# A change to a kernel

A Trainium2 kernel in raw Bass. Each change is traced through the code before it is run; then its result is given, and at the end why.

## The inputs

From the reference program:

~~~python
D_MODEL = 1024
BATCH = 1
SEQ = 256
DEPTH = 1
HEAD_DIM = 64
ATT_WIDTH = D_MODEL // 2
RWKV_WIDTH = D_MODEL - ATT_WIDTH
ATT_HEADS = ATT_WIDTH // HEAD_DIM
RWKV_HEADS = RWKV_WIDTH // HEAD_DIM
MIX_WIDTH = ATT_WIDTH + RWKV_WIDTH
DILATED_PATTERNS = ((128, 1), (512, 4), (2048, 16))
DECAY_LORA = 64
AAA_LORA = 64
GATE_LORA = 128
SHIFT_WIDTH = 3 * RWKV_WIDTH + DECAY_LORA + AAA_LORA + GATE_LORA
IN_WIDTH = 3 * ATT_WIDTH + SHIFT_WIDTH
PEER_N_KEYS = 128
PEER_N_EXPERTS = PEER_N_KEYS * PEER_N_KEYS
PEER_HEADS = 8
PEER_KEY_DIM = 256
PEER_TOPK = 16
PEER_TOKEN_BLOCK = 128
NORM_EPS = 1e-6
LNX_EPS = 64e-5
MASK_VALUE = -1e30
DEPTH_2 = 2
ROPE_THETA = 10000.0
GM_HEADS = D_MODEL // 2 // HEAD_DIM
GM_CHUNK = 128
NSA_HEADS = D_MODEL // 2 // HEAD_DIM
NSA_KV = NSA_HEADS // 4
NSA_HPG = NSA_HEADS // NSA_KV
CMP_LEN = 32
CMP_STRIDE = 16
SEL_BLOCK = 64
SEL_TOPN = 8
WINDOW = 512
Q_BLOCK = 128
POOL_WIDTH = D_MODEL // 2
POOL_WINDOWS = (2, 4, 8, 16)
S5_GROUP_CH = 16
def setup_inputs(seed=0):
    out = dict(first_inputs(seed))
    for name, value in second_inputs(seed + 1).items():
        if name != "x":
            out[name + "_2"] = value
    return out
def setup_inputs(seed=0):
    import zlib
    import numpy as np
    out = dict(_drawn_inputs(seed))
    spreads = {}
    factors = {'norm1_g': 2.911,
     'q_norm_g': 8.0,
     'k_norm_g': 8.0,
     'w_decay_up': 5.082,
     'k_k': 3.239,
     'lnx_g': 5.521,
     'lnx_b': 31.437,
     'norm2_g': 7.29}
    for name, (base, spread) in spreads.items():
        noise = np.random.default_rng([zlib.crc32(name.encode()), seed]).standard_normal(out[name].shape)
        drawn = base * np.exp(spread * noise) if base else spread * noise
        out[name] = __import__('jax').numpy.asarray(drawn.astype(out[name].dtype))
    for name, factor in factors.items():
        out[name] = (out[name] * factor).astype(out[name].dtype)
    return out
~~~

## The kernel

This version passes the check below. Parts that the changes do not touch are left out, as marked.

~~~python
from collections import namedtuple
from contextlib import ExitStack, contextmanager
import numpy as np
import concourse.bass as bass
from concourse import mybir
F32 = mybir.dt.float32
F32R = mybir.dt.float32r
U32 = mybir.dt.uint32
ACT = mybir.ActivationFunctionType
ALU = mybir.AluOpType
AXX = mybir.AxisListType.X
P = 128
# ... lines 13 to 16 left out
HD = 64
NH = 8
# ... lines 19 to 48 left out
HALF = P // 2
LEVELS = (2, 4, 8, 16, 32)
# ... lines 51 to 54 left out
def constant_matrices():
# ... lines 56 to 61 left out
    for x in range(2):
        mine = slice(x * HD, (x + 1) * HD)
# ... lines 64 to 73 left out
    for d in range(2):
# ... lines 75 to 77 left out
        mine = slice(d * HALF, (d + 1) * HALF)
        after = (j > i) if d == 0 else (j < i)
# ... lines 80 to 103 left out
def build(nc, A):
    with ExitStack() as ctx:
# ... lines 106 to 123 left out
        ps = ctx.enter_context(nc.psum_tensor("ps", [P, 8, 512], F32))
# ... lines 125 to 141 left out
        def stage(clear=()):
            mine, other = sets[stages[0] % 2], sets[1 - stages[0] % 2]
            again = stages[0] > 0
            stages[0] += 1
            with nc.Block() as block:
                if again:
                    @block.gpsimd
                    def _(pool):
                        pool.sem_clear(range(other[0].num, other[0].num + len(other)))
# ... lines 151 to 175 left out
        def product(out, tile, k, source, start, stop, turns=0, token_major=False, src=None):
# ... lines 177 to 179 left out
            for p, (a, b) in enumerate(((0, 0), (0, 1), (1, 0))):
                left, right = (source[b], w[a]) if token_major else (w[a], source[b])
                last = nc.tensor.matmul(out, left, right, start=(start and p == 0), stop=(stop and p == 2),
                                        skip_group_check=True)
            return last
        def product_both(out, tile, k, source, start, stop):
            n = split_no(tile) % PAIRS
            cols = slice(k * P, (k + 1) * P)
            nc.tensor.matmul(out, wh[:, n, cols], source.rearrange("p a t -> p (a t)"), start=start, stop=stop,
                             skip_group_check=True)
            return nc.tensor.matmul(out[:, 0:S], wl[:, n, cols], source[:, 0, :], start=False, stop=stop,
                                    skip_group_check=True)
        def split_high(act, src, gain, done):
            for k in range(KT):
                nc.scalar.activation(srch[:, k, :], src[:, k, :], ACT.Copy, scale=gain(k) if gain else 1.0
                                     ).then_inc(done, 1)
        def split_low(dve, src, gain, high_part, done):
            for k in range(KT):
                dve.wait_ge(high_part, k + 1)
                nc.vector.scalar_tensor_tensor(srcl[:, k, :], src[:, k, :], gain(k) if gain else 1.0,
                                               srch[:, k, :].bitcast(F32), ALU.mult, ALU.subtract).then_inc(done, 1)
# ... lines 201 to 204 left out
        def mean_square(pe, squared, summed, bank=7):
# ... lines 206 to 209 left out
        def sum_squares(pe, squared, begin, end):
            for k in range(begin, end):
                if squared:
                    pe.wait_ge(squared, k + 1)
                last = nc.tensor.matmul(ps[:, 7, 0:S], mat("ones"), sq[:, k, :], start=(k == 0), stop=(k == KT - 1),
                                        skip_group_check=True)
            return last
        def take_rstd(dve, summed, scaled, root, inverted, bank=7):
# ... lines 218 to 391 left out
        def projection(tmp, names, count, src, evacuate, tok_count=0, tok_evacuate=None, gain=None, copies=False, norm=None,
# ... lines 393 to 407 left out
                def bank(i):
# ... lines 409 to 421 left out
                def scalar(act):
# ... lines 423 to 455 left out
                    begin = tok_count
                    if not tok_count:
                        copy_low(0)
                        begin = 1
# ... lines 460 to 486 left out
                def tensor(pe):
# ... lines 488 to 491 left out
                    for i in range(tok_count):
# ... lines 493 to 495 left out
                        for k in range(KT // 2):
# ... lines 497 to 499 left out
                            for t in range(TT):
                                begins, ends = i % 2 == 0 and k == 0, i % 2 == 1 and k == KT // 2 - 1
# ... lines 502 to 516 left out
                    begin = tok_count
# ... lines 518 to 532 left out
                def vector(dve):
# ... lines 534 to 590 left out
                    begin = tok_count
                    if not tok_count:
                        out(0)
                        begin = 1
# ... lines 595 to 645 left out
        def feed_forward(tmp, names):
# ... lines 647 to 858 left out
            done, squares = counter(), [0]
# ... lines 860 to 961 left out
        def attention(pairs, out, tag, loads=None, given=None):
            NP = len(pairs)
            WIDE = max(sum(u["w"]) for u in pairs)
            ends = [p for p in range(NP) if p == NP - 1 or pairs[p + 1]["j"] != pairs[p]["j"]]
# ... lines 966 to 970 left out
            def blocks(u):
                at, found = 0, []
                for kt in range(len(u["v"][0])):
                    tokens = [t for t in range(TT) if u["w"][t] > kt * P]
# ... lines 975 to 977 left out
            with ExitStack() as tmp, stage() as (block, (scored, shifted, maxed, exped, probs_ready, turned, turned_back,
# ... lines 979 to 992 left out
                def _(pe):
# ... lines 994 to 1002 left out
                    def turn(p):
                        u = pairs[p]
                        pe.wait_ge(probs_ready, p + 1)
                        for x in range(2):
                            if p:
                                pe.wait_ge(turned_back, 2 * p - 1 + x)
                            for kt, tokens, n, at in blocks(u)[0]:
                                for m, t in enumerate(tokens):
                                    dst = ps[0:n, 4 + x, at + m * P:at + (m + 1) * P]
                                    begin = columns(u, t).start + kt * P
# ... lines 1013 to 1018 left out
                    def mix_in(p):
# ... lines 1020 to 1028 left out
                        for kt, tokens, n, at in blocks(u)[0]:
                            for x in range(2):
                                last = nc.tensor.matmul(ps[x * HD:(x + 1) * HD, 6 + group % 2, tokens[0] * P:S],
# ... lines 1032 to 1034 left out
                                                        skip_group_check=True)
# ... lines 1036 to 1044 left out
                def _(dve):
                    n = counter()
                    def shift(p):
# ... lines 1048 to 1064 left out
                        if small[p]:
                            dve.wait_ge(maxed, 2 * p + 2)
                            each = own.rearrange("p x (t n) -> p x t n", t=TT)
                            nc.vector.tensor_tensor(each, each, stat[:, p, 0].unsqueeze(3).broadcast_to(
# ... lines 1069 to 1071 left out
                    def weigh(p):
# ... lines 1073 to 1081 left out
                        if u.get("gate") is not None:
                            nc.vector.tensor_tensor(stat[:, p, 2], stat[:, p, 2], u["gate"], ALU.mult).then_inc(v, n.one())
                            settle()
                        if u["w"][0] == u["w"][1]:
                            each = own.rearrange("p x (t n) -> p x t n", t=TT)
                            nc.vector.tensor_tensor(each, each, stat[:, p, 2].unsqueeze(3).broadcast_to(
                                [P, 2, TT, u["w"][0]]), ALU.mult).then_inc(probs_ready, 1)
                        else:
                            for t in range(TT):
                                part = own[:, :, columns(u, t)]
                                nc.vector.tensor_tensor(part, part, stat[:, p, 2, :, t:t + 1].broadcast_to(
# ... lines 1093 to 1098 left out
                    def low_out(group):
                        low_of(pairs[ends[group]]["j"], ps[:, 6 + group % 2, 0:S])
                    for step in range(NP + 6):
# ... lines 1102 to 1105 left out
                        if given is not None:
                            if step < pairs[0]["j"]:
                                low_of(step, out[:, step, :])
                            if step >= 5 and step - 5 in ends:
                                low_out(ends.index(step - 5))
                @block.scalar
                def _(act):
# ... lines 1113 to 1134 left out
                    def copy_out(group):
                        act.wait_ge(mixed, ends[group] + 1)
                        if given is not None:
                            nc.scalar.activation(srch[:, pairs[ends[group]]["j"], :], ps[:, 6 + group % 2, 0:S], ACT.Copy
                                                 ).then_inc(handed_high, 1)
                            return
                        nc.scalar.activation(out[:, pairs[ends[group]]["j"], :], ps[:, 6 + group % 2, 0:S], ACT.Copy
                                             ).then_inc(out_copied, 1)
                    if given is not None:
                        for k in range(pairs[0]["j"]):
                            nc.scalar.activation(srch[:, k, :], out[:, k, :], ACT.Copy).then_inc(handed_high, 1)
                    for step in range(NP + 4):
# ... lines 1147 to 1150 left out
                        if step >= 4 and step - 4 in ends:
                            copy_out(ends.index(step - 4))
# ... lines 1153 to 1156 left out
        alpha, beta, kappa, rho = (sb(n, [P, 2, 4, S], where=wkv) for n in ("alpha", "beta", "kappa", "rho"))
# ... lines 1158 to 1162 left out
        def late_slot(i):
            slot = i % LATE_RING
            if i >= ADA_LATE - LATE_MORE:
                return rho[:, i - (ADA_LATE - LATE_MORE)].rearrange("p a t -> p (a t)")
            return (alpha, beta, kappa)[slot // 2][:, slot % 2].rearrange("p a t -> p (a t)")
# ... lines 1168 to 1180 left out
        bias = sb("bias", [P, NH, TT, S], where=attn)
        def load_bias(sp):
            sp.dma_start(mats[:, 1:, :], A["mats"][:, 1:, :]).then_inc(mats_in, 16)
            sp.dma_start(lora, A["lora_up"]).then_inc(lora_in, 16)
            for h in range(NH):
# ... lines 1186 to 1193 left out
        with ExitStack() as tmp, stage() as (block, (squared, summed, scaled, root, inverted, spread, c0_ready, c_ready,
# ... lines 1195 to 1202 left out
            def shifted(i):
                return rho[:, i // 4, i % 4, :] if i < 8 else shift_rest[:, i - 8, :]
            @block.sync
            def _(sp):
                for i in range(LATE_W_IN + LATE_RING, LATE_PREP):
                    late_load(sp, i)
                sp.wait_ge(table_in, 16 * NH)
# ... lines 1210 to 1254 left out
            def _(dve):
# ... lines 1256 to 1260 left out
                nc.vector.tensor_copy(c_wide[:, :, 0:1], cs[:, :].unsqueeze(2)).then_inc(c_ready, 1)
# ... lines 1262 to 1282 left out
                for b, name in enumerate(("q_norm_g", "k_norm_g")):
                    cols = slice(1024 * b, 1024 * b + 1024)
# ... lines 1285 to 1307 left out
        v_tok = vtok
# ... lines 1309 to 1315 left out
        ends = sb("ends", [P, 2, 4, 2], where=feat)
        with stage() as (block, (squashed, g_squashed, raised_w, raised_a, sig_w, sig_a, v, omka_ready, sq_ready, summed,
                                 kk_ready, kk_root, kk_inverted, spread, kk_scaled, kd_in, kb_ready, cum_done, exps,
                                 carry_in, late_copied, late_turned, mod_in, gated, g_done, bonus_sum, v_turned, v_copied,
                                 made, bk_turned, ends_in, *_)):
            DECAY = float(np.exp(-0.5))
# ... lines 1322 to 1335 left out
            def _(pe):
# ... lines 1337 to 1340 left out
                def decay_bias(d, c):
                    nc.tensor.matmul(ps[:, W_BANK[d] + c, :], mat("ones")[0:1, :],
                                     decay_row[0:1, 2 * d:2 * d + 2, :].rearrange(flat), start=True, stop=False,
                                     skip_group_check=True)
                def decay_product(d, c):
                    nc.tensor.matmul(ps[:, W_BANK[d] + c, :], zT[0:64, 20, c * P:(c + 1) * P], lora[0:64, d, :],
                                     start=False, stop=True, skip_group_check=True).then_inc(raised_w, 1)
# ... lines 1348 to 1353 left out
                def turn_chunk(bank, src, c):
                    for j in range(4):
                        last = nc.tensor.transpose(ps[:, bank, j * P:(j + 1) * P], src[:, j, c * P:(c + 1) * P],
# ... lines 1357 to 1384 left out
                for n, j in enumerate((0, 2, 1, 3)):
# ... lines 1386 to 1403 left out
                pe.wait_ge(g_done, 1)
# ... lines 1405 to 1409 left out
                for n, (d, i) in enumerate(jobs):
# ... lines 1411 to 1416 left out
                    turn_chunk(JOB_BANK[n], (beta, kappa)[i][:, d], d).then_inc(bk_turned, 1)
            @block.scalar
            def _(act):
# ... lines 1420 to 1437 left out
                for d in range(2):
                    own, other, sign = (upto, before, DECAY) if d == 0 else (before, upto, -DECAY)
# ... lines 1440 to 1443 left out
                    nc.scalar.activation(chunks(rho[:, d]), own, ACT.Exp, scale=-sign).then_inc(exps, 1)
                    nc.scalar.activation(chunks(alpha[:, d]), other, ACT.Exp, scale=-sign if d == 0 else DECAY
                                         ).then_inc(exps, 1)
                    nc.scalar.activation(ends[:, d], ps[:, CUM_BANK:CUM_BANK + 4, P - 1:3 * P + 1:2 * P + 1], ACT.Copy
# ... lines 1448 to 1451 left out
                nc.scalar.activation(gT[:, :, :].rearrange(flat), both, ACT.Copy).then_inc(g_done, 1)
                act.wait_ge(carry_in, 2)
                nc.scalar.activation(carry[:, :, :], carry[:, :, :], ACT.Exp, scale=-DECAY)
                for c in range(TT):
                    act.wait_ge(v_turned, c + 1)
                    nc.scalar.activation(v_tok[:, c, :], ps[:, (0, 7)[c], :], ACT.Copy).then_inc(v_copied, 1)
                for n, (d, i) in enumerate(jobs):
# ... lines 1459 to 1461 left out
            def _(dve):
                n = counter()
                def carry_over(d):
                    dve.wait_ge(ends_in, d + 1)
                    nc.vector.tensor_tensor(carry[:, d, :], ends[:, d, :, 0], ends[:, d, :, 1], ALU.subtract
                                            ).then_inc(carry_in, 1)
                def scaled_by_decay(d):
# ... lines 1469 to 1471 left out
                    nc.vector.tensor_tensor(beta[:, d], beta[:, d], inv2[:, d], ALU.mult).then_inc(made, 1)
                    dve.wait_ge(exps, 3 * d + 2)
                    nc.vector.tensor_tensor(rho[:, d], rho[:, d], rT, ALU.mult)
                    dve.wait_ge(exps, 3 * d + 3)
                    nc.vector.tensor_tensor(alpha[:, d], alpha[:, d], kk[:, :, :], ALU.mult)
# ... lines 1477 to 1501 left out
                dve.wait_ge(spread, 4)
                nc.vector.tensor_tensor(kk[:, :, :].rearrange(flat), kk[:, :, :].rearrange(flat), both, ALU.mult
                                        ).then_inc(kk_scaled, 1)
                dve.wait_ge(late_used, ADA_LATE)
                dve.wait_ge(kk_scaled, 1)
                for d in range(2):
                    nc.vector.tensor_tensor(beta[:, d], kk[:, :, :], aa[:, d], ALU.mult).then_inc(v, n.one())
                scaled_by_decay(0)
                dve.wait_ge(late_turned, 1)
                late_mod(3).then_inc(mod_in, 1)
                scaled_by_decay(1)
                for d in range(2):
                    carry_over(d)
                dve.wait_ge(mod_in, 1)
                nc.vector.scalar_tensor_tensor(gs[:, 1, :], mod[:, 32:40], 1.0, vec_all("norm2_g"), ALU.add, ALU.mult)
                dve.wait_ge(bonus_sum, 2)
                nc.vector.tensor_tensor(bonus[:, :, :].rearrange(flat), both, vT.rearrange(flat), ALU.mult)
        feat.close()
        states = [sb(f"state{d}", [P, NH, HD], where=solve) for d in range(2)]
        cross = sb("cross", [P, NH, HALF], where=solve)
        Y, Lm = ([sb(f"{n}{d}", [P, NH, HALF], where=solve) for d in range(2)] for n in ("prod", "lower"))
        def full(tensor, at):
            return tensor[:, at:at + 4, :].rearrange("p a (b t) -> p (a b) t", t=P)
        def halved(tensor, at):
            return tensor[:, at:at + 2, :].rearrange("p a (b t) -> p (a b) t", t=HALF)
        MT, N1 = [full(hT, 0), full(sq, 0)], [full(hT, 4), full(sq, 4)]
        N2 = [full(zT, 0), full(zT, 8)]
        LT, X, XT = [halved(zT, 4), halved(zT, 12)], [halved(zT, 6), halved(zT, 14)], [halved(mix, 4), halved(mix, 6)]
        G, SA = LT, X
        heads = "p h t -> p (h t)"
        def half_mat(name, d, part=slice(0, P)):
            return mats[part, MAT[name], d * HALF:(d + 1) * HALF]
        def every_head(m, n=NH):
            return m.unsqueeze(1).broadcast_to([m.shape[0], n, m.shape[1]])
        def place_of(h):
            return h % 2 * 4 + h // 2
        def rows(h):
            return slice(HD * (h % 2), HD * (h % 2) + HD)
        def half_rows(b):
            return slice(HALF * b, HALF * b + HALF)
        for first_chunk in (True, False):
            chunk = [0, 1] if first_chunk else [1, 0]
            cols = [slice(c * P, c * P + P) for c in chunk]
            with stage() as (block, (lt_done, x0_done, extra_done, w, *each)):
                (lt_ready, cross_ready, level_in, x_ready, xt_ready, y_done, y_copied, x_done, xt_done, masked, g_done,
                 early_ready, u_done, sa_ready, late_done, late_ready, y_ready, state_ready,
                 x0_masked) = (each[2 * i:2 * i + 2] for i in range(19))
                xt_masked = each[38:40]
                Y_BANK, X_BANK, XT_BANK, G_BANK = ((b, 4 + b) for b in range(4))
                LAST = len(LEVELS) - 1
                def bank_heads(d, b, n=HALF):
# ... lines 1553 to 1565 stand in the diff
                        if turn:
                            for d in range(2):
                                pe.wait_ge(masked[d], turn)
                        for j in range(4):
                            for d in range(2):
                                r = rows(q ^ d)
# ... lines 1572 to 1600 stand in the diff
                            if lv == 0:
# ... lines 1602 to 1656 stand in the diff
                                hv = slice(h * HD, (h + 1) * HD)
                                dst = ps[rows(h), XT_BANK[d], h // 2 * HD:(h // 2 + 1) * HD]
                                nc.tensor.matmul(dst, bk_tok[:, d, 0, hv], SA[d][:, place_of(h), :], start=True, stop=False)
                                last = nc.tensor.matmul(dst, bk_tok[:, d, 1, hv], v_tok[:, chunk[d], hv], start=False,
                                                        stop=True)
                            last.then_inc(state_ready[d], 1)
                @block.scalar
                def _(act):
                    for d in range(2):
                        early, late = half_rows(d), half_rows(1 - d)
                        act.wait_ge(lt_done, d + 1)
                        for b in range(2):
                            r = half_rows(b)
                            nc.scalar.activation(LT[d][r, :, :],
                                                 ps[r, 4 * d:4 * d + 2, :].rearrange("p b (h t) -> p (b h) t", t=P)[:, :, r],
                                                 ACT.Copy).then_inc(lt_ready[d], 1)
                        nc.scalar.activation(cross[early, :, :],
                                             ps[early, 4 * d:4 * d + 2, :].rearrange("p b (h t) -> p (b h) t", t=P)[:, :, late],
                                             ACT.Copy).then_inc(cross_ready[d], 1)
                    for lv in range(len(LEVELS)):
                        for d in range(2):
                            act.wait_ge(y_done[d], lv + 1)
                            if lv:
# ... lines 1680 to 1693 stand in the diff
                        return nc.gpsimd.tensor_tensor(Lm[d][:, :, :], LT[d][:, :, :], every_head(half_mat(f"half_level{b}", d)),
                                                       ALU.mult)
                    for d in range(2):
                        pool.wait_ge(lt_ready[d], 2)
                        lower(d, LEVELS[0]).then_inc(level_in[d], 1)
                    for lv in range(1, len(LEVELS)):
                        for d in range(2):
                            pool.wait_ge(y_done[d], lv)
                            lower(d, LEVELS[lv]).then_inc(level_in[d], 1)
                @block.vector
                def _(dve):
                    def mask_extra(lv, q):
                        dst, mask = ((MT, "strict"), (N1, "upto"), (N2, "upto"))[lv]
                        dve.wait_ge(extra_done, 2 * lv + q + 1)
                        for d in range(2):
                            at = 4 * (q ^ d)
                            nc.vector.tensor_tensor(dst[d][:, at:at + 4, :],
                                                    ps[:, G_BANK[d], :].rearrange("p (h t) -> p h t", t=P),
                                                    every_head(mat(f"{mask}{d}"), 4), ALU.mult).then_inc(masked[d], 1)
                    if first_chunk:
                        for d in range(2):
                            for odd in range(2):
                                nc.vector.memset(states[d][rows(1 - odd), 4 * odd:4 * odd + 4, :], 0.0)
                    for d in range(2):
                        dve.wait_ge(x0_done, d + 1)
                        for q in range(2):
                            nc.vector.tensor_tensor(X[d][:, 4 * q:4 * q + 4, :],
                                                    ps[:, 4 * d + 2 + q, 0:4 * HALF].rearrange("p (h t) -> p h t", t=HALF),
                                                    every_head(half_mat("half_row", d), 4), ALU.mult
                                                    ).then_inc(x0_masked[d], 1)
# ... lines 1724 to 1732 stand in the diff
                                                ALU.subtract).then_inc(xt_ready[d], 1)
                    for lv in range(len(LEVELS)):
                        if lv < 3:
                            mask_extra(lv, 0)
                        for d in range(2):
                            for matrix, bank, done, ready in ((X, 1, x_done, x_ready), (XT, 2, xt_done, xt_ready)):
                                if matrix is X and lv == LAST:
                                    continue
                                dve.wait_ge(done[d], lv + 1)
                                dve.wait_ge(ready[d], lv + 1)
                                nc.vector.tensor_tensor(matrix[d][:, :, :], matrix[d][:, :, :], bank_heads(d, bank),
                                                        ALU.subtract).then_inc(ready[d], 1)
                        if lv < 3:
                            mask_extra(lv, 1)
                    for turn in range(2):
                        for d in range(2):
                            r = half_rows(d ^ turn)
                            dve.wait_ge(u_done[d], turn + 1)
                            nc.vector.tensor_scalar(SA[d][r, :, :].rearrange(heads), ps[r, Y_BANK[d], :], -1.0, None,
                                                    ALU.mult).then_inc(sa_ready[d], 1)
                    for d in range(2):
                        dve.wait_ge(y_ready[d], 1)
                        mine = ysum[:, chunk[d], :].rearrange("p (j q e) -> p q j e", q=2, e=HD)
                        new = ps[:, X_BANK[d], :].rearrange("p (q j e) -> p q j e", q=2, e=HD)
                        if first_chunk:
                            nc.vector.tensor_copy(mine, new)
                        else:
                            nc.vector.tensor_tensor(mine, mine, new, ALU.add)
                    if first_chunk:
                        for d in range(2):
                            dve.wait_ge(state_ready[d], 1)
                            for odd in range(2):
                                nc.vector.tensor_tensor(states[d][rows(odd), 4 * odd:4 * odd + 4, :],
                                                        ps[rows(odd), XT_BANK[d], 0:4 * HD].rearrange("p (j e) -> p j e", e=HD),
                                                        carry[rows(odd), d, :].unsqueeze(2).broadcast_to([HD, 4, HD]),
                                                        ALU.mult)
        solve.close()
        with ExitStack() as tmp, stage() as (block, (v, centred, squared, root, normed, turned, root_in, *_)):
            st = sb("st", [P, 2, 16], where=tmp)
            y = ysum[:, :, :].rearrange("p c (h e) -> p (c h) e", e=HD)
            ysq = sq[:, 0:4, :].rearrange("p a t -> p (a t)").rearrange("p (h e) -> p h e", e=HD)
            @block.scalar
            def _(act):
                act.wait_ge(centred, 1)
                nc.scalar.activation(ysq, y, ACT.Square).then_inc(squared, 1)
                act.wait_ge(root_in, 1)
                nc.scalar.activation(st[:, 1, :], st[:, 1, :], ACT.Sqrt).then_inc(root, 1)
            @block.vector
            def _(dve):
                n = counter()
                nc.vector.tensor_reduce(st[:, 0, :], y, AXX, ALU.add).then_inc(v, n.one())
# ... lines 1784 to 1786 left out
                nc.vector.tensor_tensor(y, y, st[:, 0, :].unsqueeze(2).broadcast_to([P, 16, HD]),
# ... lines 1788 to 1796 left out
                nc.vector.tensor_tensor(y, y, st[:, 1, :].unsqueeze(2).broadcast_to([P, 16, HD]),
# ... lines 1798 to 1826 left out
        best = sb("best", [P, TT, NH, TOPK], where=peer)
        digits = sb("digits", [P, TOPK], where=peer)
        scores = [free[:, :, :].rearrange("p k t -> p (k t)").rearrange("p (s h n) -> p s h n", s=2, h=NH)
# ... lines 1830 to 1832 left out
        HEADS = TT * NH
# ... lines 1834 to 1836 left out
        late = [sem(f"late{i}") for i in range(18)]
        tmp_even = ExitStack()
        with ExitStack() as tmp, stage() as (block, (counted, exp_in, exped, gates_done, dotted, gelued, weighed,
# ... lines 1840 to 1851 left out
            row = sb("row", [P, ROWS, 2 * D], where=tmp)
# ... lines 1853 to 1880 left out
            cmp_gate = sb("cmp_gate", [P, TT, NH], where=nsa)
# ... lines 1882 to 1887 left out
            ws = sb("ws", [P, NH, P], where=gates_in)
            gb = sb("gb", [P, 4, P], where=gates_in)
            even_in = sem("even_in")
            def load_even(sp):
                for dst, name in ((ws[:, :, :], "gm_w"), (gb[:, :, :], "gm_b"), (cos[:, :], "cos"), (sin[:, :], "sin"),
# ... lines 1893 to 1895 left out
                    sp.dma_start(dst, A[name]).then_inc(even_in, 16)
            every = iter(others + late)
# ... lines 1898 to 1902 left out
            def ahead_of(head):
                return head + 3 if head else NH
# ... lines 1905 to 1925 left out
            def _(pool):
                nc.gpsimd.iota(digits[:, :], [[1, TOPK]], base=0, channel_multiplier=0,
                               allow_small_or_imprecise_dtypes=True).then_inc(counted, 1)
# ... lines 1929 to 1941 left out
            def _(pe):
                def query(i):
# ... lines 1944 to 1947 left out
                    def constants():
# ... lines 1949 to 1952 left out
                        for k in range(KT):
                            cols = slice(k * P, (k + 1) * P)
                            nc.tensor.matmul(const_columns(i), wh[:, n, cols], shifts[:, k, :], start=(k == 0),
                                             stop=False, skip_group_check=True)
                            last = nc.tensor.matmul(const_columns(i), wl[:, n, cols], shifts[:, k, :], start=False,
                                                    stop=(k == KT - 1), skip_group_check=True)
# ... lines 1959 to 2002 left out
                def turn(t):
                    pe.wait_ge(query_out, T_QUERY)
                    pe.wait_ge(score_copied, 2 * NH)
# ... lines 2006 to 2010 left out
                for s in range(TT * SLOTS):
# ... lines 2012 to 2015 left out
                    for half in range(2):
                        last = nc.tensor.matmul(y_part(t, half), diag[:, s % DIAGS, :],
                                                row[:, s % ROWS, D + half * 512:D + (half + 1) * 512],
                                                start=(slot == 0), stop=(slot == SLOTS - 1), skip_group_check=True)
# ... lines 2020 to 2031 left out
                    if ahead < NH:
# ... lines 2033 to 2044 left out
            def _(act):
                def gate_exp(head):
                    t, cols = head // NH, slice(head % NH * TOPK, (head % NH + 1) * TOPK)
                    act.wait_ge(exp_in, head + 1)
                    nc.scalar.activation(gates[:, t, cols], best[:, t, head % NH, :], ACT.Exp,
# ... lines 2050 to 2069 left out
                def half_source(t, k):
                    cols = slice(t * P, (t + 1) * P)
# ... lines 2072 to 2105 left out
                for s in range(TT * SLOTS):
# ... lines 2107 to 2132 left out
                    if ahead < NH:
# ... lines 2134 to 2149 left out
            def _(dve):
                n = counter()
                def choose(head, meanwhile):
                    t, h = head // NH, head % NH
# ... lines 2154 to 2158 left out
                    def top16(units):
                        for u, (values, out, places) in enumerate(units):
                            settle(u)
                            nc.vector.max(out[:, 0:8], values).then_inc(chosen, n.one())
                        for values, out, places in units:
                            settle(len(units) - 1)
                            nc.vector.max_index(places[:, 0:8], out[:, 0:8], values).then_inc(chosen, n.one())
                        for values, out, places in units:
                            settle(len(units) - 1)
                            nc.vector.match_replace(values, out[:, 0:8], values, -3e38).then_inc(chosen, n.one())
                        for values, out, places in units:
                            settle(len(units) - 1)
                            nc.vector.max(out[:, 8:16], values).then_inc(chosen, n.one())
                        for values, out, places in units:
                            settle(len(units) - 1)
                            nc.vector.max_index(places[:, 8:16], out[:, 8:16], values).then_inc(chosen, n.one())
                    if head:
                        dve.wait_ge(picked, head)
                    if head < NH:
# ... lines 2178 to 2180 left out
                    nc.vector.tensor_tensor(sums[:, :, :], top[:, 0].unsqueeze(2).broadcast_to(four),
                                            top[:, 1].unsqueeze(1).broadcast_to(four), ALU.add).then_inc(chosen, n.one())
# ... lines 2183 to 2194 left out
                    for half in range(2):
                        settle(1)
                        nc.vector.tensor_tensor(hot[:, half], digits[:, :].unsqueeze(1).broadcast_to(four),
                                                halff[:, half].unsqueeze(2).broadcast_to(four), ALU.is_equal
                                                ).then_inc(chosen, n.one())
                    for half in range(2):
                        settle(1)
                        nc.vector.tensor_tensor(hot[:, half], hot[:, half], atf[:, half].unsqueeze(1).broadcast_to(four),
# ... lines 2203 to 2209 left out
                def finish_gates(head):
                    t, cols = head // NH, slice(head % NH * TOPK, (head % NH + 1) * TOPK)
# ... lines 2212 to 2279 left out
                dve.wait_ge(counted, 1)
# ... lines 2281 to 2333 left out
        with ExitStack() as tmp, stage(late) as (block, (gelu_u, gelu_v, root_in, root, v, normed, w_masked, gated, sig, rotated,
# ... lines 2335 to 2395 left out
            def _(dve):
# ... lines 2397 to 2400 left out
                for kv in range(2):
                    for part in range(2):
                        src = ez[:, 8 + kv, 16 * part:16 * part + 16 * NC_CMP].rearrange("p (n l) -> p l n", l=16)
                        nc.vector.tensor_tensor(blocks[:, kv, 16 * part:16 * part + 16, :], src,
                                                pe_cmp[:, kv, 16 * part:16 * part + 16].unsqueeze(2)
                                                .broadcast_to([P, 16, NC_CMP]), ALU.add).then_inc(pooled, 1)
# ... lines 2407 to 2432 left out
                nc.vector.tensor_tensor(turned_qk[:, :, :], ps[:, 0:3, :].rearrange("p b (c t) -> p (b c) t", t=S),
                                        sin[:, :].unsqueeze(1).broadcast_to([P, 6, S]), ALU.mult).then_inc(v, n.one())
# ... lines 2435 to 2505 left out
        def double(pool, size, parts, until, first):
# ... lines 2507 to 2510 left out
            for part in range(parts):
                of = slice(part * each, (part + 1) * each)
# ... lines 2513 to 2607 left out
        def odd_mixer(tmp, names, came, ffn_written, decay_rows, b_views, work):
# ... lines 2609 to 2645 left out
            def tensor(pe):
# ... lines 2647 to 2685 left out
                def read_out(g):
# ... lines 2687 to 2691 left out
                    for n, (b, part, ready, count) in enumerate(terms):
                        pe.wait_ge(ready, count)
# ... lines 2694 to 2696 left out
                        for i in range(4):
                            last = nc.tensor.matmul(ps[quarter(i), 4 + g, 1:PAIRED], s5_cl[:, part, 4 * g + i, :],
                                                    b[:, i, 0:PAIRED - 1], start=False, stop=(n == 3),
                                                    skip_group_check=True)
                    last.then_inc(out_ready, 1)
                def pool_of(pair):
                    pe.wait_ge(tok_out, pair + 1)
                    for g in (2 * pair, 2 * pair + 1):
                        chans = slice(g * P, (g + 1) * P)
                        bank = pool_bank(g)
                        nc.tensor.matmul(bank[:, 0:P], ozt[:, 0, chans], band[:, g, 0:P], start=True, stop=True,
                                         skip_group_check=True)
                        nc.tensor.matmul(bank[:, P:S], ozt[:, 1, chans], band[:, g, P:S], start=True, stop=False,
                                         skip_group_check=True)
# ... lines 2711 to 2823 left out
            def vector(dve):
# ... lines 2825 to 2828 left out
                def evacuate_tok(pair):
                    dve.wait_ge(tiles_used, split_no(first + FEATURES + 2 * pair + 1) + 1)
                    tt(ozt[:, :, pair * S:(pair + 1) * S], tok_bank(pair).rearrange("p (t f) -> p t f", t=TT),
                       rstd_two[:, :].unsqueeze(2).broadcast_to([P, TT, S]), ALU.mult).then_inc(tok_out, 1)
# ... lines 2833 to 2853 left out
                def add(g):
                    dve.wait_ge(multiplied, 4 * g + 4)
                    tt(a1, a1, a2, ALU.add).then_inc(added, 1)
                    tt(a3, a3, a4, ALU.subtract).then_inc(added, 1)
# ... lines 2858 to 3083 left out
    first = (np.arange(P) < HALF).astype(np.float32)[:, None]
# ... lines 3085 to 3143 left out
~~~

## The check

Each version is built for the chip and then run in the instruction-level simulator with its race detector on. The run must end, and the outputs must be finite and agree with the reference within bounds. A version can fail by a data race, a semaphore race, a deadlock, NaN or inf, wrong values, a read of memory that it has not written, or a refusal by the build. The simulator fills memory that was never written with NaN and refuses most reads of bytes that still belong to an earlier tile. The race detector takes semaphore waits and drains, with what follows from them, as order. Queue order serves between TensorE's matmuls and transposes, except in the row-tile case below; on another engine it does not order a compute instruction's write after an earlier compute instruction's read, whatever the distance. It also counts as data races, when nothing orders them, two engines on one PSUM bank and 32-partition quadrant, reads included; two matmuls from different row tiles of one tiling mode into one bank and quadrant; and two Pool instructions in which different Q7 cores both read or both write the same 16 partitions, the cores being counted from each operand's start partition. A wait on an engine's compute instruction covers its earlier compute instructions. Most reads of SBUF or PSUM bytes last written under another tensor's name are refused, padding included.

## Change 1, to the kernel above

~~~diff
--- before.py
+++ after.py
@@ -1553,13 +1553,24 @@
                     return ps[:, 4 * d + b, 0:NH * HALF].rearrange("p (h t) -> p h t", t=n)
                 @block.tensor
                 def _(pe):
-                    def blocks_of(d, bank, left, right, counted):
+                    def block(d, bank, to, left, right, of, at):
+                        return nc.tensor.matmul(ps[half_rows(to), bank, at * HALF:(at + 1) * HALF],
+                                                left[half_rows(of), at, :], right[half_rows(of), at, :], start=True,
+                                                stop=True)
+                    def lower_product(d):
                         for at in range(NH):
                             for b in range(2):
-                                r = half_rows(b)
-                                last = nc.tensor.matmul(ps[r, bank, at * HALF:(at + 1) * HALF], left[r, at, :],
-                                                        right[r, at, :], start=True, stop=True)
-                        last.then_inc(counted, 1)
+                                last = block(d, Y_BANK[d], 1 - b, Lm[d], X[d], b, at)
+                        last.then_inc(y_done[d], 1)
+                    def inverse_products(d, last_level):
+                        for at in range(NH):
+                            for b in range(2):
+                                if not last_level:
+                                    x_last = block(d, X_BANK[d], b, XT[d], Y[d], 1 - b, at)
+                                last = block(d, XT_BANK[d], 1 - b, Y[d], XT[d], 1 - b, at)
+                            if at == NH - 1 and not last_level:
+                                x_last.then_inc(x_done[d], 1)
+                        last.then_inc(xt_done[d], 1)
                     def extra(lv, q):
                         left, right = ((kappa, alpha), (beta, rho), (kappa, rho))[lv]
                         turn = 2 * lv + q
@@ -1572,29 +1583,56 @@
                                 last = nc.tensor.matmul(ps[:, G_BANK[d], j * P:(j + 1) * P], left[r, d, j, cols[d]],
                                                         right[r, d, j, cols[d]], start=True, stop=True)
                         last.then_inc(extra_done, 1)
-                    def with_state(d, bank, left, matrix, ends):
+                    def of_states(bank, left, swapped):
+                        for d in range(2):
+                            both_heads = states[d][:, :, :].rearrange("p (q j) e -> p j q e", q=2)
+                            for j in range(4):
+                                for b in range(2) if swapped else (None,):
+                                    r = slice(0, P) if b is None else half_rows(1 - b)
+                                    tokens = cols[d] if b is None else slice(cols[d].start + b * HALF,
+                                                                             cols[d].start + (b + 1) * HALF)
+                                    nc.tensor.matmul(ps[r, bank[d], :].rearrange("p (q j e) -> p j q e", q=2, e=HD)[:, j],
+                                                     left[:, d, j, tokens], both_heads[:, j], start=(j == 0), stop=False,
+                                                     skip_group_check=True)
+                    def triangles(bank, matrix, right, begun, swapped, ends):
+                        begun = {(d, t) for d in range(2) for t in range(2)} if begun else set()
+                        def put(d, h, s, t):
+                            at = place_of(h)
+                            last = nc.tensor.matmul(ps[half_rows(1 - t if swapped else t), bank[d], at * HD:(at + 1) * HD],
+                                                    matrix[d][half_rows(s), at, t * HALF:(t + 1) * HALF],
+                                                    right(d, h)[half_rows(s)], start=((d, t) not in begun), stop=ends,
+                                                    skip_group_check=True)
+                            begun.add((d, t))
+                            return last
                         for h in range(NH):
-                            at = place_of(h)
-                            dst = ps[:, bank, at * HD:(at + 1) * HD]
-                            if not first_chunk:
-                                nc.tensor.matmul(dst, left[:, d, h // 2, cols[d]], states[d][:, at, :],
-                                                 start=(h == 0), stop=False, skip_group_check=True)
-                            last = nc.tensor.matmul(dst, matrix[d][:, at, :], v_tok[:, chunk[d], h * HD:(h + 1) * HD],
-                                                    start=(h == 0 and first_chunk), stop=ends, skip_group_check=True)
-                        return last
+                            put(1, h, 1, 0)
+                            put(0, h, 0, 0)
+                            put(0, h, 1, 1)
+                        for h in range(NH):
+                            put(1, h, 0, 0)
+                            second = put(1, h, 1, 1)
+                            first = put(0, h, 0, 1)
+                        return first, second
+                    def values(d, h):
+                        return v_tok[:, chunk[d], h * HD:(h + 1) * HD]
+                    def with_states(bank, left, matrix, swapped):
+                        if not first_chunk:
+                            of_states(bank, left, swapped)
+                        return triangles(bank, matrix, values, not first_chunk, swapped, False)
                     for d in range(2):
                         for h in range(NH):
                             last = nc.tensor.matmul(ps[:, 4 * d + h % 2, h // 2 * P:h // 2 * P + P],
                                                     beta[rows(h), d, h // 2, cols[d]],
                                                     alpha[rows(h), d, h // 2, cols[d]], start=True, stop=True)
                         last.then_inc(lt_done, 1)
-                        for h in range(NH):
-                            for b in range(2):
-                                mine = slice(chunk[d] * P + b * HALF, chunk[d] * P + (b + 1) * HALF)
-                                last = nc.tensor.matmul(
-                                    ps[half_rows(b), 4 * d + 2 + h % 2, h // 2 * HALF:(h // 2 + 1) * HALF],
-                                    alpha[rows(h), d, h // 2, mine], beta[rows(h), d, h // 2, mine], start=True,
-                                    stop=True)
+                        for j in range(4):
+                            for n, (left, right) in enumerate(((alpha, beta), (beta, alpha))):
+                                for h in (2 * j, 2 * j + 1):
+                                    for b in range(2):
+                                        mine = slice(chunk[d] * P + b * HALF, chunk[d] * P + (b + 1) * HALF)
+                                        last = nc.tensor.matmul(
+                                            ps[half_rows(b ^ n), 4 * d + 2 + h % 2, (4 * n + j) * HALF:(4 * n + j + 1) * HALF],
+                                            left[rows(h), d, j, mine], right[rows(h), d, j, mine], start=True, stop=True)
                         last.then_inc(x0_done, 1)
                     for lv in range(len(LEVELS)):
                         for d in range(2):
@@ -1602,55 +1640,53 @@
                                 pe.wait_ge(cross_ready[d], 1)
                             pe.wait_ge(level_in[d], lv + 1)
                             pe.wait_ge(x_ready[d], lv + 1)
-                            blocks_of(d, Y_BANK[d], Lm[d], X[d], y_done[d])
+                            lower_product(d)
                             if lv == 0 and d == 0:
                                 for e in range(2):
                                     pe.wait_ge(x0_masked[e], 2)
+                                    pe.wait_ge(xt_masked[e], 1)
                                 extra(0, 0)
                         if lv in (1, 2):
                             extra(lv, 0)
                         elif lv == 3:
                             for d in range(2):
                                 pe.wait_ge(masked[d], 6)
-                                with_state(d, G_BANK[d], alpha, MT, False).then_inc(g_done[d], 1)
+                            for last, done in zip(with_states(G_BANK, alpha, MT, True), g_done):
+                                last.then_inc(done, 1)
                         elif lv == LAST:
-                            for d in range(2):
-                                with_state(d, X_BANK[d], rho, N2, False)
+                            with_states(X_BANK, rho, N2, False)
                         for d in range(2):
                             pe.wait_ge(y_copied[d], lv + 1)
                             pe.wait_ge(xt_ready[d], lv + 1)
-                            if lv < LAST:
-                                blocks_of(d, X_BANK[d], XT[d], Y[d], x_done[d])
-                            blocks_of(d, XT_BANK[d], Y[d], XT[d], xt_done[d])
+                            inverse_products(d, lv == LAST)
                         if lv < 3:
                             extra(lv, 1)
                     for b, turn in ((0, 0), (1, 1)):
                         for d in range(2):
-                            r = half_rows(d ^ b)
+                            r, other = half_rows(d ^ b), half_rows(1 - (d ^ b))
                             if turn == 0:
                                 pe.wait_ge(xt_ready[d], len(LEVELS) + 1)
                                 pe.wait_ge(early_ready[d], 1)
                             else:
                                 pe.wait_ge(late_ready[d], 1)
                             for at in range(NH):
-                                last = nc.tensor.matmul(ps[r, Y_BANK[d], at * HALF:(at + 1) * HALF], XT[d][r, at, :],
-                                                        G[d][r, at, :], start=True, stop=True)
+                                last = nc.tensor.matmul(ps[r, Y_BANK[d], at * HALF:(at + 1) * HALF], XT[d][other, at, :],
+                                                        G[d][other, at, :], start=True, stop=True)
                             last.then_inc(u_done[d], 1)
                         if turn == 0:
                             for d in range(2):
-                                early, late = half_rows(d), half_rows(1 - d)
+                                early = half_rows(d)
                                 pe.wait_ge(sa_ready[d], 1)
                                 for at in range(NH):
-                                    last = nc.tensor.matmul(ps[late, G_BANK[d], at * HALF:(at + 1) * HALF],
+                                    last = nc.tensor.matmul(ps[early, G_BANK[d], at * HALF:(at + 1) * HALF],
                                                             cross[early, at, :], SA[d][early, at, :], start=False,
                                                             stop=True, skip_group_check=True)
                                 last.then_inc(late_done[d], 1)
                     for d in range(2):
                         pe.wait_ge(sa_ready[d], 2)
-                        for at in range(NH):
-                            last = nc.tensor.matmul(ps[:, X_BANK[d], at * HD:(at + 1) * HD], N1[d][:, at, :],
-                                                    SA[d][:, at, :], start=False, stop=True, skip_group_check=True)
-                        last.then_inc(y_ready[d], 1)
+                    for last, ready in zip(triangles(X_BANK, N1, lambda d, h: SA[d][:, place_of(h), :], True, False, True),
+                                           y_ready):
+                        last.then_inc(ready, 1)
                     if first_chunk:
                         for d in range(2):
                             for h in range(NH):
@@ -1680,14 +1716,16 @@
                                 act.wait_ge(xt_done[d], lv)
                             nc.scalar.activation(Y[d][:, :, :], bank_heads(d, 0), ACT.Copy).then_inc(y_copied[d], 1)
                     for d in range(2):
-                        early = half_rows(d)
+                        early_at = half_rows(1 - d)
                         act.wait_ge(g_done[d], 1)
                         act.wait_ge(level_in[d], len(LEVELS))
-                        nc.scalar.activation(G[d][early, :, :], bank_heads(d, 3)[early], ACT.Copy).then_inc(early_ready[d], 1)
+                        nc.scalar.activation(G[d][early_at, :, :], bank_heads(d, 3)[early_at], ACT.Copy
+                                             ).then_inc(early_ready[d], 1)
                     for d in range(2):
-                        late = half_rows(1 - d)
+                        late_at = half_rows(d)
                         act.wait_ge(late_done[d], 1)
-                        nc.scalar.activation(G[d][late, :, :], bank_heads(d, 3)[late], ACT.Copy).then_inc(late_ready[d], 1)
+                        nc.scalar.activation(G[d][late_at, :, :], bank_heads(d, 3)[late_at], ACT.Copy
+                                             ).then_inc(late_ready[d], 1)
                 @block.gpsimd
                 def _(pool):
                     def lower(d, b):
@@ -1724,9 +1762,11 @@
                         dve.wait_ge(x0_masked[d], 2)
                         nc.vector.tensor_tensor(X[d][:, :, :], every_head(half_mat("half_ident", d)), X[d][:, :, :],
                                                 ALU.subtract).then_inc(x_ready[d], 1)
-                        dve.wait_ge(lt_ready[d], 2)
-                        nc.vector.tensor_tensor(XT[d][:, :, :], LT[d][:, :, :], every_head(half_mat("half_level1", d)),
-                                                ALU.mult).then_inc(xt_masked[d], 1)
+                        nc.vector.tensor_tensor(XT[d][:, :, :].rearrange("p (q h) t -> p q h t", q=2),
+                                                ps[:, 4 * d + 2:4 * d + 4, 4 * HALF:8 * HALF].rearrange(
+                                                    "p q (h t) -> p q h t", t=HALF),
+                                                half_mat("half_level1", d).unsqueeze(1).unsqueeze(1).broadcast_to(
+                                                    [P, 2, 4, HALF]), ALU.mult).then_inc(xt_masked[d], 1)
                     for d in range(2):
                         dve.wait_ge(xt_masked[d], 1)
                         nc.vector.tensor_tensor(XT[d][:, :, :], every_head(half_mat("half_ident", d)), XT[d][:, :, :],
~~~

### Trace

1. Hunks in order.
- `blocks_of` becomes `block`, `lower_product` and `inverse_products`; Y and XT outputs move to the opposite partition half. Banks: Y 0/4, X 1/5, XT 2/6, G 3/7.
- `with_state` becomes `of_states`, `triangles` and `with_states`, 64×64 matmuls with their own start flags; the X0 loop also writes `beta`ᵀ`alpha` into columns 256:512 of banks 4d+2, 4d+3.
- Level loop: new wait on `xt_masked`; the U matmuls read half `other`; the `cross` product goes to `early`; the N1 product goes through `triangles`.
- ScalarE copies `G` from swapped halves.
- VectorE builds `XT` from PSUM; the wait on `lt_ready` goes.

2. Layout of the solve. The n=1 products put block b of `beta`ᵀ`alpha` on half 1-b, so XT is swapped from the start. `half_level1` and `half_ident` are applied unswapped; their construction is left out. `lower_product` reads Lm[b], X[b] and writes half 1-b. The X update reads XT[1-b], Y[1-b], which is block b, and writes half b. The XT update writes 1-b. G block t lies on half 1-t. The early copy takes half 1-d, block d, and U reads `other`=1-d into r=d. The cross result for block 1-d goes to half d, where that block lies. The indices agree.

3. Triangle choice. d=0 uses (s,t) = (0,0), (1,1), (0,1); d=1 uses (1,0), (0,0), (1,1). Line 79, `after = (j > i) if d == 0 else (j < i)`, points the same way; the full masks are left out.

4. Start flags. First chunk: `begun` is empty, so each (d,t) gets one start, which clears its own two quadrants. In bank 7, `put(1,0,1,0)` starts half 1, h=1..7 overwrite on clear bits, and the second loop's `put(1,h,0,0)` adds. `put(1,0,1,1)` starts half 0 only. Second chunk: `of_states` starts both halves at j=0; j=1..3 write new columns, and the triangles add. No start wipes a live group. The strided output is two runs of 64 fp32 columns, 128 in all, inside one bank.

5. VectorE's new PSUM read. Columns 256:512 of banks 4d+2, 4d+3 are written in full: 4 j × 64 columns, both halves. `dve.wait_ge(x0_done, d + 1)` for both d precedes it, and `x0_done` sits on the last matmul. TensorE next writes banks 3 and 7 in `extra(0, 0)`, behind the new `pe.wait_ge(xt_masked[e], 1)`; banks 2 and 6 later still. ScalarE reads banks 4d, 4d+1 at that time, so no bank is shared. One input lies in PSUM, which is legal.

6. The dropped `dve.wait_ge(lt_ready[d], 2)`. Bank 4d is rewritten by `lower_product` behind `cross_ready[d]` and `level_in[d]`, which cover ScalarE's reads; bank 4d+1 later. ScalarE's write of G over LT keeps `act.wait_ge(level_in[d], len(LEVELS))`. Closed.

7. Semaphore counts. `y_done`, `x_done`, `xt_done`, `g_done`, `y_ready`: one increment per level or stage, as the waits expect. `x_done` now fires one matmul before the XT group ends; that matmul writes bank 2 while VectorE reads bank 1. No wait cycle appears: `masked[d]` reaches 6 before lv=3.

8. Row tiles in the solve. The Trainium skill, page "PSUM — Partial Sum Buffer", says different row tiles must not reach one bank at the same time and software has to order them; the check counts this per bank and quadrant within a tiling mode. In `lower_product`, bank 0 half 1 is always written from row tile 0 and half 0 from row tile 1. `inverse_products` writes bank 1 half b from row tile 1-b, and bank 2 half h from row tile h. In these two functions each bank half keeps one row tile across levels.

9. The X0 loop. Row tile h%2 writes bank 4d+2+h%2 on both halves; one row tile per bank. Later, bank 2 half 1 receives row tile 1 from `inverse_products` after row tile 0 here, also 64×64. Between them TensorE waits on `x0_masked`, which follows `x0_done`. Ordered.

10. U and cross matmuls. U writes bank Y half r from row tile 1-r, matching `lower_product`. The cross product for d=0 writes bank 3 half 0 from row tile 0; `triangles` wrote that half last from row tile 0, earlier from row tile 1, all covered by `g_done` → `early_ready` → U → `sa_ready`.

11. Row tiles inside `triangles`, lv=3, swapped. Are two row tiles aimed at one bank half with no wait?
- First loop: `put(1,h,1,0)` row tile 1 → bank 7 half 1; `put(0,h,0,0)` row tile 0 → bank 3 half 1; `put(0,h,1,1)` row tile 1 → bank 3 half 0.
- Second loop: `put(1,h,0,0)` row tile 0 → bank 7 half 1; `put(1,h,1,1)` row tile 1 → bank 7 half 0; `put(0,h,0,1)` row tile 0 → bank 3 half 0.
Bank 7 half 1 gets row tile 1 at h=0..7, then row tile 0. Bank 3 half 0 gets row tile 1, then row tile 0. All operands are 64 partitions by 64 columns, one tiling mode.

12. Distance at the seam. The stream runs `put(1,7,1,0)`, `put(0,7,0,0)`, `put(0,7,1,1)`, then `put(1,0,0,0)`, `put(1,0,1,1)`, `put(0,0,0,1)`. The conflicting pairs are three instructions apart, in the same quadrants at other columns (448:512 and 0:64); for equal h they add into the same columns. No `wait_ge`, drain or increment stands between the two loops. The only waits, `pe.wait_ge(masked[d], 6)`, come before the whole call. The Trainium skill, page "TensorE: Matmul & The Clock Gate", shows matmuls on different row groups running concurrently, starting about 4 ns apart. The interleaving lets a same-row-tile matmul stand between each pair: `put(0,7,0,0)` and `put(0,7,1,1)` precede `put(1,0,0,0)`. In-order completion is stated there, but a start held until an earlier row tile's matmul has finished is not; the check says queue order does not serve across row tiles. The replaced `with_state` used full 128-row matmuls and had no such pair.

13. The same seam returns at lv=4 (banks 1, 5 with N2) and in the N1 call, in both chunks. At lv=4, unswapped, bank 1 half 0 also gets row tile 0 from `put(0,h,0,0)` after row tile 1 from `inverse_products`. Its waits: `x_ready[d]` ≥ 5 follows `x_done[d]` ≥ 4, so that pair is ordered. The N1 call follows `sa_ready[d]` ≥ 2, whose chain through `u_done` covers the N2 writes.

14. Weighing. Layouts, start flags, counts and the cross-engine bank accesses close on quoted lines; values rest partly on constants left out. The pair in steps 11 and 12 has no wait on any schedule and is first met at lv=3 of the first chunk, bank 7 half 1, before any output is compared. The remaining doubt is whether the detector credits the intervening matmuls as order across row tiles; its stated rule does not. The forecast is a PSUM row-tile race.

Verdict before the run: it fails with a data race (chance of passing: 27 in 100).

### Result

The version failed with a data race.

~~~text
PsumBankConflict: PSUM bank conflict (core 0): PE WRITE(ps) and the earlier PE WRITE(ps) both use PSUM bank 7, partitions 64-95, and nothing orders them: the earlier instruction is PE instruction #1160 and engine PE is only synchronized with PE instructions through #1106. PSUM collision: two Tensor Engine matmuls from different row tiles (stationary operands at SBUF partitions 64 and 0, tiling mode 64x64) write the same PSUM bank quadrant (partitions 64-127 and 64-127) without ordering. The PE array runs different row tiles of one tiling mode concurrently; on trn2 this is NRT error 1004 (PSUM_COLLISION) at 4 or more fp32 columns per matmul and silently wrong sums at 1-2 columns.
Prior Instruction I-2285 :  PE Matmult out=[dt.float32@ps_set+266176:[[4096, 64], [1, 64]]] in=[dt.float32@vtok_set+66496:[[1024, 64], [1, 64]], dt.float32@sq_set+131968:[[2048, 64], [1, 64]]] start_tensor_calc=False stop_tensor_calc=False tile_size=(64, 64) tile_position=(64, 64) 
Current Instruction I-2288 :  PE Matmult out=[dt.float32@ps_set+265728:[[4096, 64], [1, 64]]] in=[dt.float32@vtok_set+512:[[1024, 64], [1, 64]], dt.float32@sq_set:[[2048, 64], [1, 64]]] start_tensor_calc=False stop_tensor_calc=False tile_size=(64, 64) tile_position=(0, 64) 
~~~

## Trying a fix

Step 12's seam is confirmed: instruction I-2285 is `put(1, 7, 1, 0)` and I-2288 is `put(1, 0, 0, 0)`, in bank 7, with PE synchronized only through #1106, before #1160. The repair needs a completion wait between the loops; inside `triangles` it serves all three calls.

~~~diff
--- before.py
+++ after.py
@@ -1595,4 +1595,5 @@
                                                      left[:, d, j, tokens], both_heads[:, j], start=(j == 0), stop=False,
                                                      skip_group_check=True)
+                    seams = [0]
                     def triangles(bank, matrix, right, begun, swapped, ends):
                         begun = {(d, t) for d in range(2) for t in range(2)} if begun else set()
@@ -1608,5 +1609,8 @@
                             put(1, h, 1, 0)
                             put(0, h, 0, 0)
-                            put(0, h, 1, 1)
+                            before_seam = put(0, h, 1, 1)
+                        before_seam.then_inc(w, 1)
+                        seams[0] += 1
+                        pe.wait_ge(w, seams[0])
                         for h in range(NH):
                             put(1, h, 0, 0)
~~~

The wait on the first loop's last matmul covers its earlier ones, so both row tiles of each bank half are ordered. `w` has no other use in this printed stage; its counts run 1, 2, 3, each increment following the previous wait. Remaining risks are values resting on left-out masks, and the second chunk, where 64-row `triangles` matmuls follow 128-row `of_states` matmuls without a wait but in another tiling mode. These leave moderate doubt. Chance of passing: 82 in 100.

The patched version passed the check.

The run confirms that the wait on `w` closes the seam in all three `triangles` calls of both chunks; the patched version was not run on a chip. It cures the fault: both row tiles of each bank half are ordered by completion. It also orders pairs on different bank halves, which the rule does not ask for. The change's 64-row products stay.

## Why change 1 failed

The rule that decides the case is in the check and in the Trainium skill, page "PSUM — Partial Sum Buffer": two row tiles of one tiling mode writing one bank and quadrant have to be ordered by software. Before the change `with_state` contracted over all 128 rows, so none of its outputs had a second row tile.

Skill page and message agree that a chip raises error 1004 on such an overlap at 4 or more columns, here 64; whether matmuls three apart overlap there is not run.

The trace in hindsight. Steps 11 and 12 decided it. Step 1 is false in part: "64×64 matmuls" holds for `triangles`, but `of_states` contracts over 128 rows and writes 128 columns. The doubt of step 14 is settled: intervening matmuls give no order across row tiles. Steps 2 and 3 rested on left-out masks; the patched version keeps those layouts and terms, which confirms them in the simulator. The further seams of steps 11 and 13 do not appear in the message of the failing run; in the patched version the same wait orders them.

To carry over. When a 128-row matmul is split into 64-row matmuls that write one PSUM bank, list bank, output quadrants and row tile for each. Two row tiles of one tiling mode on one bank and quadrant must be ordered by a semaphore wait or a drain, or by what follows from these, whatever their columns or the matmuls in between.
